# A change to a kernel

A Trainium2 kernel in raw Bass. Each change is traced through the code before it is run; then its result is given, and at the end why.

## The inputs

From the reference program:

~~~python
D_MODEL = 1024
BATCH = 1
SEQ = 256
DEPTH = 2
HEAD_DIM = 64
SWA_HEADS = 8
SWA_KV_HEADS = 2
SWA_WINDOW = 128
SWA_BLOCK = SWA_WINDOW
RWKV_HEADS = 8
RWKV_DIM = RWKV_HEADS * HEAD_DIM
RWKV_W_LORA = 64
RWKV_A_LORA = 64
RWKV_G_LORA = 128
RWKV_GN_EPS = 64e-5
NSA_HEADS = 16
NSA_KV_HEADS = 4
CMP_LEN = 32
CMP_STRIDE = 16
CMP_HIDDEN = 256
SEL_LEN = 64
N_SEL = 8
NSA_WINDOW = 256
NSA_QBLOCK = 64
N_BRANCH = 3
D_FF = 2816
CONV_WIDTH = 3
NORM_EPS = 1e-6
N_EVEN = (DEPTH + 1) // 2
N_ODD = DEPTH // 2
SWA_Q_COLS = SWA_HEADS * HEAD_DIM
SWA_KV_COLS = SWA_KV_HEADS * HEAD_DIM
SWA_COLS = SWA_Q_COLS + 2 * SWA_KV_COLS
RWKV_SPLITS = (RWKV_DIM, RWKV_DIM, RWKV_DIM, RWKV_W_LORA, RWKV_A_LORA, RWKV_G_LORA)
RWKV_COLS = sum(RWKV_SPLITS)
HY_COLS = SWA_COLS + RWKV_COLS
HY_OUT = SWA_Q_COLS + RWKV_DIM
NSA_KV_COLS = NSA_KV_HEADS * HEAD_DIM
NSA_SPLITS = (NSA_HEADS * HEAD_DIM,) + (NSA_KV_COLS,) * 6 + (NSA_HEADS * N_BRANCH,)
NSA_COLS = sum(NSA_SPLITS)
N_MIXERS = 2
def setup_inputs(seed=0):
    out = dict(first_inputs(seed))
    for name, value in second_inputs(seed + 1).items():
        if name != "x":
            out[name + "_2"] = value
    return out
def setup_inputs(seed=0):
    import zlib
    import numpy as np
    out = dict(_drawn_inputs(seed))
    spreads = {}
    factors = {'swa_sinks': 2.867,
     'rwkv_ln_b': 5.994,
     'nsa_cmp_pos_k': 8.0,
     'ffn_conv_b': 6.701,
     'b_mod_2': 2.996,
     'ssd_conv_b_2': 8.0,
     'ssd_d_2': 8.0,
     'ssd_norm_g_2': 4.263,
     'mla_q_norm_g_2': 8.0,
     'mla_kv_norm_g_2': 8.0,
     'mla_w_uq_2': 2.71,
     'mla_q_head_g_2': 8.0,
     'mla_k_head_g_2': 8.0}
    for name, (base, spread) in spreads.items():
        noise = np.random.default_rng([zlib.crc32(name.encode()), seed]).standard_normal(out[name].shape)
        drawn = base * np.exp(spread * noise) if base else spread * noise
        out[name] = jnp.asarray(drawn.astype(out[name].dtype))
    for name, factor in factors.items():
        out[name] = (out[name] * factor).astype(out[name].dtype)
    return out
~~~

## The kernel

This version passes the check below. Parts that the changes do not touch are left out, as marked.

~~~python
import math
from contextlib import ExitStack
import numpy as np
import concourse.bass as bass
from concourse import mybir
F32 = mybir.dt.float32
F32R = mybir.dt.float32r
I32 = mybir.dt.int32
ALU = mybir.AluOpType
ACT = mybir.ActivationFunctionType
AXX = mybir.AxisListType.X
P = 128
T = 256
NT = T // P
# ... lines 15 to 18 left out
HD = 64
EPS = 1e-6
BIG = 1e30
CHUNK = 1024
RING = 4
SLOT = 3 * CHUNK
# ... lines 25 to 32 left out
    out, at, pos = [], {}, 0
# ... lines 34 to 36 left out
        at[name] = (pos, a.shape[1])
# ... lines 38 to 100 left out
    params, at, pos = [], {}, 0
# ... lines 102 to 105 left out
        at[name] = (pos, a.shape[1])
# ... lines 107 to 188 left out
class Progress:
    def __init__(self, sem):
        self.sem, self.n = sem, 0
    def count(self, _ins):
        self.n += 1
        return (self.sem, self.n)
SLAB = 100672
H_AT, W_AT, R_AT = 0, 16384, 49152
OUT_AT = (R_AT + 24576, (R_AT, R_AT + 8192, R_AT + 16384))
def build(nc, dram, out, pat, cat):
    V, A, E, G = nc.vector, nc.scalar, nc.tensor, nc.gpsimd
    ctx = ExitStack()
    with ctx:
# ... lines 202 to 218 left out
        htok_at = htok_base - slab_base
# ... lines 220 to 225 left out
        early_in = ctx.enter_context(nc.semaphore("early_in"))
# ... lines 227 to 245 left out
        ident = early[:, 0:P]
# ... lines 247 to 251 left out
        def bank(b):
            return psum[:, b, :]
        def banks(b, n):
            return psum[:, b:b + n, :].rearrange("p b n -> p (b n)")
        class Region:
            made = 0
            def __init__(self, at, end=SLAB):
                self.at, self.end = at, end
            def take(self, n, dt=F32):
                Region.made += 1
                ap = nc.alloc_sbuf_tensor_at(f"buf{Region.made}", [P, n], dt, offset=slab_base + self.at)
                self.at += (4 * n + 31) // 32 * 32
                assert self.at <= self.end
                return ap[:, :]
# ... lines 266 to 268 left out
        def vl(ins):
            p = dve.count(ins)
            V.wait_ge(*p)
            return p
# ... lines 273 to 280 left out
        go = (early_in, 16)
# ... lines 282 to 287 left out
        def _(_e):
            V.memset(eps_col, EPS)
            vl(V.memset(one_col, 1.0).then_inc(dve.sem, 1))
            V.wait_ge(*go)
        cols_set = (dve.sem, dve.n)
        @block.scalar
        def _(_e):
            A.wait_ge(*cols_set)
            al(A.activation(table_col, one_col, ACT.Sqrt).then_inc(act.sem, 1))
            A.wait_ge(*go)
        @block.tensor
        def _(_e):
            E.wait_ge(*go)
        class Ring:
# ... lines 302 to 304 left out
            rows = 0
# ... lines 306 to 323 left out
        def load_row(n):
            free = Ring.row_free
            Ring.rows += 1
            @block.sync
            def _(sp):
                sp.wait_ge(*free)
                sp.dma_start(rowb[:, :], dram["rows"][n]).then_inc(row_in, 16)
            return (row_in, 16 * Ring.rows)
        def rstd_of(ss, n, scale, eps, ready):
            @block.vector
            def _(_e):
                V.wait_ge(*ready)
                Ring.p = vl(V.tensor_scalar(ss, ss, scale, eps, ALU.mult, ALU.add).then_inc(dve.sem, 1))
            @block.scalar
            def _(_e):
                A.wait_ge(*Ring.p)
                Ring.p = act.count(A.activation(ss, ss, ACT.Sqrt).then_inc(act.sem, 1))
# ... lines 341 to 345 left out
        def whole(ap):
            return ap.bitcast(F32)
        def halves(at, n):
            return Region(at).take(2 * n * T, F32R).rearrange("p (a k t) -> p a k t", a=2, k=n)
        def chunk_parts(at):
            return Region(at).take(2 * CHUNK, F32R).rearrange("p (a w) -> p a w", a=2)
        def load_table(func):
            @block.scalar
            def _(_e):
                al(A.activation(table_col, one_col, func).then_inc(act.sem, 1))
        PASSES = ((0, 0), (0, 1), (1, 0))
        def add_normed(done, row):
# ... lines 358 to 360 left out
            def _(_e):
                for t in range(NT):
                    A.wait_ge(*done[t])
# ... lines 364 to 376 left out
        def add_gated(done, row):
            added = []
            @block.vector
            def _(_e):
                V.wait_ge(*row)
                for t in range(NT):
                    V.wait_ge(*done[t])
# ... lines 384 to 386 left out
        def norm_transpose(gain, shift, added, parts, bias=None):
            sx = small[:, NT:2 * NT]
            roots, scaled, moved, evacs, ready = [], [], [], [], []
# ... lines 390 to 405 left out
            def turn(ks, t, half):
                @block.tensor
                def _(_e):
                    E.wait_ge(*scaled[t + half])
                    for k in ks:
# ... lines 411 to 413 left out
                        if t:
                            moved.append(pe.count(ins.then_inc(pe.sem, 1)))
            def bring(k):
                @block.scalar
                def _(_e):
                    A.wait_ge(*moved[k])
# ... lines 420 to 422 left out
            def split(kk):
                @block.vector
                def _(_e):
                    V.wait_ge(*evacs[kk.stop - 1])
                    vl(V.tensor_copy(parts[:, 0, kk, :], hT[:, kk, :]).then_inc(dve.sem, 1))
                    p = dve.count(V.tensor_tensor(parts[:, 1, kk, :], hT[:, kk, :], whole(parts[:, 0, kk, :]),
                                                  ALU.subtract).then_inc(dve.sem, 1))
# ... lines 430 to 459 left out
        def split_chunk(raw, parts, full, free):
            @block.scalar
            def _(_e):
# ... lines 463 to 465 left out
                Ring.p = act.count(A.activation(parts[:, 0, :], raw, ACT.Copy).then_inc(act.sem, 1))
            @block.vector
            def _(_e):
                V.wait_ge(*Ring.p)
                V.wait_ge(*full)
                Ring.p = dve.count(V.tensor_tensor(parts[:, 1, :], raw, whole(parts[:, 0, :]),
                                                   ALU.subtract).then_inc(dve.sem, 1))
            return Ring.p
        def projection(name, n, h, tokens=(), widths={}, wide=()):
            wp = [chunk_parts(W_AT + 8192 * c) for c in range(3)]
# ... lines 476 to 481 left out
            def prepare(c):
# ... lines 483 to 487 left out
                raw = slot_ap(s, SLOT)[:, (c % 3) * CHUNK:(c % 3 + 1) * CHUNK]
# ... lines 489 to 501 left out
            def main(evac, h_pts):
                freed = [()] * 4
                done = []
                first = 0
                if 0 not in tokens:
                    first = 2
                    @block.tensor
                    def _(_e):
                        for c in range(2):
                            E.wait_ge(*made[c][2])
                        for k in range(KC):
                            E.wait_ge(*h_pts[k])
                            for c in range(2):
# ... lines 515 to 518 left out
                                if k == KC - 1:
                                    done.append(pe.count(ins.then_inc(pe.sem, 1)))
                    wp_free[0:2] = [done[0]], [done[1]]
                    freed[0] = evac(0, bank(4), done[0])
                for c in range(first, n):
                    prepare(c + 1)
                    s, raw, point_w = made[c]
                    b = bank(4 + c % 4)
                    @block.tensor
                    def _(_e):
# ... lines 529 to 553 left out
                        else:
                            w = wp[c % 3].rearrange("p a (k n) -> p a k n", k=KC)
                            for k in range(KC):
                                for n_, (wa, ha) in enumerate(PASSES):
                                    ins = E.matmul(b[:, 0:T], w[:, wa, k, :], h[:, ha, k, :], start=k + n_ == 0,
                                                   stop=k == KC - 1 and n_ == 2)
                        done.append(pe.count(ins.then_inc(pe.sem, 1)))
                    if c in tokens:
                        Ring.used[s] = Ring.used[s][-1:] + [done[c]] if c % 3 else [done[c]]
                    else:
                        wp_free[c % 3] = [done[c]]
                    if c and c - 1 not in wide:
                        freed[(c - 1) % 4] = evac(c - 1, bank(4 + (c - 1) % 4), done[c - 1])
                    if c - 1 in wide:
                        evac(c - 1, None, None)
                    if c - 2 in wide:
                        freed[(c - 2) % 4] = freed[(c - 1) % 4]
# ... lines 571 to 581 stand in the diff
                while len(self.loads) * 3 < min(last, self.n):
                    k = 3 * len(self.loads)
                    m = min(3, self.n - k)
                    self.loads.append(load(dram[self.name][k:k + m], m))
            def chunk(self, k):
                s, full = self.loads[k // 3]
                return s, slot_ap(s, SLOT)[:, (k % 3) * D:(k % 3 + 1) * D], full
            def w_high(self, k, free=None):
                _s, raw, full = self.chunk(k)
# ... lines 591 to 607 stand in the diff
                def _(_e):
                    for point in ready + self.p_free[k % 4]:
                        A.wait_ge(*point)
                    self.lhs_high_at[k] = act.count(A.activation(self.parts[:, 0, k % 4, :], self.lhs[:, k, :], ACT.Copy).then_inc(act.sem, 1))
            def lhs_low(self, k):
                @block.vector
                def _(_e):
# ... lines 615 to 638 stand in the diff
                steps.w_free, steps.p_free = [ready] * 3, [ready] * 4
            Ring.mod_free = [ready] * 4
            for k in range(n):
                steps.load_to(k + 1)
                if k == n - 7:
                    steps.load_to(n)
                    nxt["load_a"]()
                if k == n - 4:
                    nxt["load_b"]()
                if k >= first:
                    if k not in steps.lhs_at:
                        steps.lhs_high(k, [] if feed is None else [feed(k)])
                        steps.lhs_low(k)
                    if k not in steps.w_at:
                        steps.w_high(k)
                        steps.w_low(k)
                    steps.product(k)
                if k == n - 4:
                    nxt["pre_a"](ready)
                if k == n - 2:
                    nxt["pre_b"](ready)
            load_table(ACT.Sqrt)
            return steps.done
# ... lines 662 to 670 left out
        def ffn(name, gain, shift, conv=None, row=None, gate=None, mods=range(0)):
# ... lines 672 to 688 left out
            def mod_weights(c):
# ... lines 690 to 692 left out
                free = Ring.mod_free[z]
# ... lines 694 to 700 left out
            def split_up(j, free):
# ... lines 702 to 707 left out
                for g in range(2):
                    part = slice(g * CHUNK, (g + 1) * CHUNK)
                    raw = slot_ap(s, SLOT)[:, part]
                    @block.scalar
                    def _(_e):
                        Ring.p = act.count(A.activation(wu[j % 2][:, 0, part], raw, ACT.Copy).then_inc(act.sem, 1))
                    @block.vector
                    def _(_e):
                        V.wait_ge(*full)
                        V.wait_ge(*Ring.p)
                        up_split[j, g] = dve.count(V.tensor_tensor(wu[j % 2][:, 1, part], raw, whole(wu[j % 2][:, 0, part]),
                                                                   ALU.subtract).then_inc(dve.sem, 1))
            def split_down(j, free):
                s, full = slot[j]
                raw = slot_ap(s, SLOT)[:, 2 * CHUNK:]
                @block.scalar
                def _(_e):
                    for point in free:
                        A.wait_ge(*point)
                    Ring.p = act.count(A.activation(wd[j % 2][:, 0, :], raw, ACT.Copy).then_inc(act.sem, 1))
                @block.vector
                def _(_e):
                    V.wait_ge(*Ring.p)
                    down_split[j] = dve.count(V.tensor_tensor(wd[j % 2][:, 1, :], raw, whole(wd[j % 2][:, 0, :]),
                                                              ALU.subtract).then_inc(dve.sem, 1))
# ... lines 733 to 817 left out
            def hidden(j, step):
# ... lines 819 to 846 left out
                def _(_e):
# ... lines 848 to 853 left out
                    hid[j] = dve.count(V.tensor_tensor(hr[z][:, 1, :], hf[z], whole(hr[z][:, 0, :]),
                                                       ALU.subtract).then_inc(dve.sem, 1))
# ... lines 856 to 905 left out
        def attention(units, keys, ready, at, swap=0):
# ... lines 907 to 930 left out
            def exponentials(n, u):
# ... lines 932 to 938 left out
                def _(_e):
                    V.wait_ge(*u["scores"])
                    V.wait_ge(*state["p_free"][n % 3])
# ... lines 942 to 950 left out
                    if u.get("sinks") is not None:
                        vl(V.tensor_tensor(mx, mx, u["sinks"], ALU.max).then_inc(dve.sem, 1))
                        vl(V.tensor_tensor(xtra, u["sinks"], mx, ALU.subtract).then_inc(dve.sem, 1))
# ... lines 954 to 1044 left out
        def hybrid():
            h = halves(H_AT, KC)
            load_a, load_b, pre_a, pre_b, project = projection("w_hy_in", 21, h, tokens=(20,))
            def run(h_pts, nxt):
                return hybrid_run(h_pts, project, nxt)
            return dict(load_a=load_a, load_b=load_b, pre_a=pre_a, pre_b=pre_b, run=run, gain=early[:, P:P + KC], shift=None, h=h)
        def hybrid_run(h_pts, project, nxt):
            ar = Region(R_AT)
            r_, k_, v_, ld_, cum_, a_, g_, kk_, bon_ = (ar.take(4 * T) for _ in range(9))
# ... lines 1054 to 1060 stand in the diff
            omka = small[:, 32:36]
            hn = small[:, 64:80]
            qT = htok_[:, 0:4 * T].rearrange("p (c t) -> p c t", c=4)
# ... lines 1064 to 1067 left out
            r, k, v, ld, cum, a, g, kk, bon, t1, t2 = (
                z.rearrange("p (c t) -> p c t", c=4) for z in (r_, k_, v_, ld_, cum_, a_, g_, kk_, bon_, t1_, t2_))
            vt, bt, kt = (z.rearrange("p (t d) -> p t d", t=NT) for z in (vt_, bt_, cum_))
            decay = -math.exp(-0.5)
            two = [slice(o * HD, (o + 1) * HD) for o in range(2)]
# ... lines 1073 to 1081 left out
            def beside(c):
# ... lines 1083 to 1126 left out
                if c == 7:
# ... lines 1128 to 1132 left out
                    def _(_e):
                        V.wait_ge(*at["cum"])
                        at["prev"] = dve.count(V.tensor_tensor(t1_, cum_, ld_, ALU.subtract).then_inc(dve.sem, 1))
# ... lines 1136 to 1158 left out
                if c == 10:
                    @block.scalar
                    def _(_e):
                        A.wait_ge(*at["norm"])
                        at["root"] = act.count(A.activation(hn, bank(2)[:, 0:16], ACT.Sqrt).then_inc(act.sem, 1))
# ... lines 1164 to 1202 left out
                if c == 14:
                    @block.vector
                    def _(_e):
                        V.wait_ge(*at["blend"])
                        V.wait_ge(*at["kk"])
                        at["k"] = dve.count(V.tensor_tensor(k_, k_, bon_, ALU.mult).then_inc(dve.sem, 1))
# ... lines 1209 to 1227 left out
                if c == 16:
                    @block.vector
                    def _(_e):
                        V.wait_ge(*at["k"])
                        at["rk"] = dve.count(V.tensor_tensor(bon_, r_, k_, ALU.mult).then_inc(dve.sem, 1))
# ... lines 1233 to 1262 left out
            def evac(c, b, p):
# ... lines 1264 to 1291 left out
                free = (Ring.q,)
                beside(c)
                return free
# ... lines 1295 to 1300 stand in the diff
            for gq in range(2):
                for t in range(NT):
                    u = dict(branch=0, scale=1.0, slopes=slopes[4 * gq:4 * gq + 4], sinks=sinks[:, 4 * gq:4 * gq + 4],
# ... lines 1304 to 1308 left out
                             out=oT[:, 2 * gq:2 * gq + 2, t * P:(t + 1) * P])
# ... lines 1310 to 1318 left out
            Q = low.take(4 * T).rearrange("p (t d) -> p t d", t=NT)
            assert low.at <= H_AT + 20736
            LM = t1_.rearrange("p (m s) -> p m s", m=16)
            MV = t2_.rearrange("p (t d) -> p t d", t=NT)
# ... lines 1323 to 1332 left out
            def gram(lhs, rhs, first):
                done = []
                for o in range(2):
                    for n in range(8):
                        for hb in range(2):
                            tok = slice(n // 4 * P + hb * HD, n // 4 * P + (hb + 1) * HD)
                            ins = E.matmul(bank(first + o)[two[hb], n * HD:(n + 1) * HD], lhs[two[o], n % 4, tok],
                                           rhs[two[o], n % 4, tok], start=True, stop=True)
                    done.append(pe.count(ins.then_inc(pe.sem, 1)))
# ... lines 1342 to 1379 left out
            x_ready, lm_read = [None] * 2, [None] * 2
            lt_pts, lm_pts, xt_ready = [None] * 2, [None] * 2, [None] * 2
# ... lines 1382 to 1393 left out
            def _(_e):
                for u in units[2:4]:
                    A.wait_ge(*u["summed"])
                    swa_out = act.count(A.activation(u["out"], bank(6 + u["group"])[:, 0:2 * P].rearrange("p (c n) -> p c n", c=2),
                                                     ACT.Copy).then_inc(act.sem, 1))
# ... lines 1399 to 1404 stand in the diff
                    if lm_read[o] is not None:
                        V.wait_ge(*lm_read[o])
                    V.wait_ge(*lt_pts[o])
                    lm_pts[o] = dve.count(V.tensor_tensor(LM[:, half[o], :], LT[:, half[o], :], eight(levt[:, l, :]),
# ... lines 1409 to 1445 left out
            for l in range(1, LEVELS):
                t_pts, upd = [], []
                for o in range(2):
                    @block.tensor
                    def _(_e):
                        E.wait_ge(*lm_pts[o])
# ... lines 1452 to 1454 left out
                        lm_read[o] = blocks(bank(o), o, LM, X)
                    @block.scalar
                    def _(_e):
                        A.wait_ge(*lm_read[o])
                        if l > 1:
# ... lines 1460 to 1465 stand in the diff
                        A.wait_ge(crow_in, 16)
                        al(A.activation(crow[:, :], crow[:, :], ACT.Silu).then_inc(act.sem, 1))
# ... lines 1468 to 1493 left out
                if l in extra:
                    lhs, rhs, mask, dst, made = extra[l]
                    @block.tensor
                    def _(_e):
# ... lines 1498 to 1500 left out
                        at["gram"] = gram(lhs, rhs, 6)
                    @block.vector
                    def _(_e):
                        for point in swa_read:
                            V.wait_ge(*point)
                        for o in range(2):
                            V.wait_ge(*at["gram"][o])
# ... lines 1508 to 1513 stand in the diff
                        E.wait_ge(*tok_done)
                        E.wait_ge(*at["MT"])
                        for t in range(NT):
                            for point in bank_free[6 + t]:
                                E.wait_ge(*point)
                            for h_ in range(8):
                                for hb in range(2):
                                    hc = slice(h_ * HD, (h_ + 1) * HD)
                                    ins = E.matmul(bank(6 + t)[two[hb], hc], MT[two[hb], mat(t, h_), :], vt[two[hb], t, hc],
                                                   start=True, stop=True)
                            at["MV", t] = pe.count(ins.then_inc(pe.sem, 1))
                    @block.scalar
                    def _(_e):
                        for t in range(NT):
                            A.wait_ge(*at["MV", t])
                            at["mv"] = act.count(A.activation(MV[:, t, :], bank(6 + t), ACT.Copy).then_inc(act.sem, 1))
                            bank_free[6 + t] = [at["mv"]]
                    @block.vector
                    def _(_e):
                        V.wait_ge(*at["bon"])
                        V.wait_ge(*at["g"])
                        for c in range(4):
                            at["bb"] = dve.count(V.scalar_tensor_tensor(bon[:, c, :], bon[:, c, :], prm("ln_b")[:, c:c + 1],
                                                                       g[:, c, :], ALU.add, ALU.mult).then_inc(dve.sem, 1))
                    @block.scalar
                    def _(_e):
                        A.wait_ge(*at["bon"])
# ... lines 1541 to 1547 stand in the diff
                E.wait_ge(*at["mv"])
                E.wait_ge(*xt_ready[0])
                E.wait_ge(*xt_ready[1])
                for t in range(NT):
# ... lines 1552 to 1554 left out
                    for h_ in range(8):
                        for hb in range(2):
                            hc = slice(h_ * HD, (h_ + 1) * HD)
                            ins = E.matmul(bank(t)[two[hb], hc], XT[two[hb], mat(t, h_), :], MV[two[hb], t, hc],
# ... lines 1559 to 1565 left out
                    at["Q", t] = pe.count(ins.then_inc(pe.sem, 1))
            for t in range(NT):
                @block.scalar
                def _(_e):
                    A.wait_ge(*at["W", t])
                    if t == 0:
                        A.wait_ge(*lm_read[0])
                        A.wait_ge(*lm_read[1])
                    at["w", t] = act.count(A.activation(W[:, t, :], bank(t), ACT.Copy).then_inc(act.sem, 1))
                @block.vector
                def _(_e):
# ... lines 1577 to 1587 stand in the diff
                t, hb, _tok = tokens_of(q4)
                for h_ in range(8):
                    c, o, hc = h_ // 2, h_ % 2, slice(h_ * HD, (h_ + 1) * HD)
                    E.matmul(H[q4][two[o], c, :], kt[two[hb], t, hc], vt[two[hb], t, hc], start=True, stop=False)
                    ins = E.matmul(H[q4][two[o], c, :], bt[two[hb], t, hc], W[two[hb], t, hc], start=False, stop=True)
                return pe.count(ins.then_inc(pe.sem, 1))
            def through_q(q4, dst, rhs):
                t, hb, _tok = tokens_of(q4)
                for h_ in range(8):
                    ins = E.matmul(dst[q4][two[h_ % 2], h_ // 2, :], Q[two[hb], t, h_ * HD:(h_ + 1) * HD], rhs(t, hb, h_),
# ... lines 1598 to 1610 left out
            GT = [None] + [T2[:, 4 * n:4 * n + 4, :] for n in range(2)]
# ... lines 1612 to 1626 left out
            def _(_e):
                V.wait_ge(*at["H", 0])
                at["S", 0] = dve.count(V.tensor_tensor(ST[0], H[0], decayed(0), ALU.mult).then_inc(dve.sem, 1))
                V.wait_ge(*at["H", 1])
                V.wait_ge(*at["S", 0])
                at["sum"] = dve.count(V.tensor_tensor(ST[1], H[1], ST[0], ALU.add).then_inc(dve.sem, 1))
                at["r", 1] = dve.count(V.tensor_tensor(R[0], RS[1], rh[:, :, tokens_of(1)[2]], ALU.add).then_inc(dve.sem, 1))
            @block.scalar
            def _(_e):
# ... lines 1636 to 1641 stand in the diff
                state_sum(2)
                E.wait_ge(*at["q", 1])
                at["H", 2] = through_q(2, RS, a1_of)
                E.wait_ge(*at["S", 0])
                at["G", 2] = through_q(2, G, bt_of)
                E.wait_ge(*at["gt", 1])
                at["R", 3] = through_q(3, RS, a1_of)
            @block.scalar
            def _(_e):
                A.wait_ge(*at["G", 2])
                at["gt", 2] = act.count(A.activation(GT[2], G[2], ACT.Copy).then_inc(act.sem, 1))
            for n in range(1, 4):
                t, hb, tok = tokens_of(n)
                @block.tensor
                def _(_e):
                    E.wait_ge(*at["S", n - 1])
                    if n < 3:
# ... lines 1659 to 1665 stand in the diff
                        at["own", 0] = own_output(0)
                        at["own", 1] = own_output(1)
                    else:
# ... lines 1669 to 1672 left out
                        else:
                            todo = (3,)
                        for q4 in todo:
# ... lines 1676 to 1682 stand in the diff
                def _(_e):
# ... lines 1684 to 1690 stand in the diff
                        V.wait_ge(*at["S", 1])
                        at["sum"] = dve.count(V.tensor_tensor(ST[2], H[2], ST[1], ALU.add).then_inc(dve.sem, 1))
                        V.wait_ge(*at["R", 3])
# ... lines 1694 to 1699 stand in the diff
                return spread(z.rearrange("p (h o) -> p h o", o=1), [P, 8, HD])
            centered, squared, roots, turned, moved = [], [], [], [], []
            for t in range(NT):
                @block.scalar
# ... lines 1704 to 1709 stand in the diff
                def _(_e):
                    V.wait_ge(*moved[t])
                    V.wait_ge(*at["y", 2 * t + 1])
                    y = yc[rows, t].rearrange("p (c o) i -> p c o i", o=2)
# ... lines 1714 to 1720 stand in the diff
                                                                     ALU.mult, ALU.add).then_inc(dve.sem, 1)))
                @block.scalar
                def _(_e):
                    A.wait_ge(*centered[t])
                    squared.append(act.count(A.activation(sq[:, t], yc[:, t], ACT.Square).then_inc(act.sem, 1)))
            for t in range(NT):
                @block.vector
                def _(_e):
                    V.wait_ge(*squared[t])
                    vl(V.tensor_reduce(sq_sums[:, t, :], sq[:, t], AXX, ALU.add).then_inc(dve.sem, 1))
# ... lines 1731 to 1733 left out
                def _(_e):
                    A.wait_ge(*Ring.q)
                    roots.append(act.count(A.activation(sq_sums[:, t, :], sq_sums[:, t, :], ACT.Sqrt).then_inc(act.sem, 1)))
            for t in range(NT):
                @block.vector
                def _(_e):
                    V.wait_ge(*roots[t])
                    vl(V.reciprocal(sq_sums[:, t, :], sq_sums[:, t, :]).then_inc(dve.sem, 1))
                    Ring.q = dve.count(V.tensor_tensor(yc[:, t], yc[:, t], over_heads(sq_sums[:, t, :]), ALU.mult).then_inc(dve.sem, 1))
                @block.tensor
                def _(_e):
# ... lines 1745 to 1752 stand in the diff
                def _(_e):
# ... lines 1754 to 1763 stand in the diff
            load_a, load_b, pre_a, pre_b, project = projection("w_ns_in", 21, h, tokens=(16,), widths={16: 48}, wide=(17, 19))
            def run(h_pts, nxt):
                return nsa_run(h_pts, project, nxt)
            return dict(load_a=load_a, load_b=load_b, pre_a=pre_a, pre_b=pre_b, run=run, gain=prm("mix_pre_g1"), shift=None, h=h)
        def nsa_run(h_pts, project, nxt):
            row_point = load_row(2)
            ar = Region(W_AT + 24576)
            qx_at = ar.at
            qx = ar.take(16 * T).rearrange("p (h t) -> p h t", h=16)
            k_at = ar.at
# ... lines 1774 to 1781 left out
            raw = [ar.take(T) for _ in range(2)]
# ... lines 1783 to 1797 left out
            oT = hT
# ... lines 1799 to 1818 left out
            def swap(kv, half):
                dst, g0, z = (kc2, vc2)[kv], 2 * half, raw[half]
                @block.scalar
                def _(_e):
                    A.wait_ge(*at["raw"])
# ... lines 1824 to 1921 left out
            def short_max(t):
                mx = cst_[:, 32 * t:32 * t + 16]
                @block.vector
                def _(_e):
# ... lines 1926 to 1930 left out
                    at["short_max", t] = dve.count(V.tensor_tensor(cs[t], cs[t], spread(mx.rearrange("p (h o) -> p h o", o=1), [P, 16, 16]),
                                                                   ALU.subtract).then_inc(dve.sem, 1))
# ... lines 1933 to 1948 left out
            def short_turn(t, free):
                @block.tensor
                def _(_e):
                    E.wait_ge(*at["short_norm", t])
                    E.wait_ge(*free)
# ... lines 1954 to 2064 left out
            scored, s_free, made, normed, p_free, turned = {}, {}, {}, {}, {}, {}
# ... lines 2066 to 2096 left out
            def exponentials(n):
# ... lines 2098 to 2106 left out
                def _(_e):
                    A.wait_ge(*at["max"])
                    if n >= 3:
                        A.wait_ge(*p_free[n - 3])
# ... lines 2111 to 2126 left out
            def turn(n):
                s, blocks_ = s_buf[n % 3], units[n][2] + 1
                @block.tensor
                def _(_e):
# ... lines 2131 to 2136 left out
                    p_free[n] = pe.count(ins.then_inc(pe.sem, 1))
            def turn_copy(n):
                z = group_of(n)
                @block.scalar
                def _(_e):
                    A.wait_ge(*p_free[n])
# ... lines 2143 to 2226 left out
            ready = [(act.sem, act.n), (dve.sem, dve.n), (pe.sem, pe.n)]
            done = out_project(steps, ready, nxt, feed, 3)
# ... lines 2229 to 2238 left out
        def ssd_run(h_pts, project, nxt):
# ... lines 2240 to 2308 left out
            def beside(c):
# ... lines 2310 to 2367 left out
                if c == 17:
                    @block.vector
                    def _(_e):
                        V.wait_ge(*at["cum"])
                        at["acum"] = vl(V.tensor_copy(acum, bank(0)[:, 0:2 * P]).then_inc(dve.sem, 1))
                        at["bias"] = dve.count(V.tensor_tensor(
                            bias.rearrange("p (a n) -> p a n", a=4), u1.rearrange("p (a n) -> p a n", a=4),
                            acum.rearrange("p (a n) -> p a n", a=4)[:, :, 0:32], ALU.subtract).then_inc(dve.sem, 1))
# ... lines 2376 to 2397 left out
                        at["rows"] = dve.count(V.tensor_tensor(sel[0:64, :], ident[0:64, 0:32], ident[0:64, 32:64],
                                                               ALU.add).then_inc(dve.sem, 1))
# ... lines 2400 to 2464 left out
            sq = [ar.take(T) for _ in range(2)]
# ... lines 2466 to 2476 left out
            def rows(h):
                q = h % 2
                @block.tensor
                def _(_e):
                    if h >= 2:
                        E.wait_ge(*x_free[h - 2])
                    else:
                        E.wait_ge(*at["masks"])
                        E.wait_ge(*at["rows"])
# ... lines 2486 to 2542 left out
            def square(c):
                @block.scalar
                def _(_e):
# ... lines 2546 to 2548 left out
                    sq_made[c] = act.count(A.activation(sq[c % 2], xb[:, c, :], ACT.Square).then_inc(act.sem, 1))
# ... lines 2550 to 2590 left out
            def _(_e):
                A.wait_ge(*at["ms"])
                at["rms"] = act.count(A.activation(rs, rs, ACT.Sqrt).then_inc(act.sem, 1))
# ... lines 2594 to 2620 left out
            done = out_project(steps, scanned, nxt, feed)
# ... lines 2622 to 2631 left out
        def mla_run(h_pts, project, nxt):
# ... lines 2633 to 2647 left out
            sq = [ar.take(512) for _ in range(2)]
# ... lines 2649 to 2657 left out
            oT = hT
            at = {}
            two = lambda z: z.rearrange("p (t n) -> p t n", t=NT)
            over_t = lambda z: spread(z.rearrange("p (o n) -> p o n", o=1), [P, NT, z.shape[1]])
            @block.vector
            def _(_e):
# ... lines 2664 to 2673 left out
                for dst, quarter in ((sinr, 0.0), (cosr, 0.25)):
                    vl(V.tensor_scalar(rn, ang, 1.0 / two_pi, quarter, ALU.mult, ALU.add).then_inc(dve.sem, 1))
# ... lines 2676 to 2715 left out
            def split_kv(n):
                s, full = k_loads[n // 2]
                free = [at["kv", n - 2]] if n >= 2 else [at["h_done"]]
# ... lines 2719 to 2742 left out
            def k_squares(n):
                for t in range(NT):
                    z = (2 * n + t) % 2
                    @block.scalar
                    def _(_e):
# ... lines 2748 to 2750 left out
                        at["k_sq", n, t] = act.count(A.activation(sq[z], bank(KV_BANKS[n][t]), ACT.Square).then_inc(act.sem, 1))
# ... lines 2752 to 2783 left out
            def rope_k():
                @block.vector
                def _(_e):
# ... lines 2787 to 2793 left out
                    vl(V.tensor_tensor(kr[:, :, 0:16], kr[:, :, 0:16], r, ALU.subtract).then_inc(dve.sem, 1))
# ... lines 2795 to 2895 left out
            def split_q(m):
                s, full = q_loads[m // 2]
                raw = slot_ap(s, SLOT)[:, (m % 2) * 1536:(m % 2 + 1) * 1536].rearrange("p (k n) -> p k n", k=3)
# ... lines 2899 to 2997 left out
            scored, s_free, made, normed, p_free, turned, summed, o_free, done_at = ({} for _ in range(9))
# ... lines 2999 to 3138 left out
            ready = [(act.sem, act.n), (dve.sem, dve.n), (pe.sem, pe.n)]
            done = out_project(steps, ready, nxt, feed, 3)
# ... lines 3141 to 3184 left out
~~~

## The check

Each version is built for the chip and then run in the instruction-level simulator with its race detector on. The run must end, and the outputs must be finite and agree with the reference within bounds. A version can fail by a data race, a semaphore race, a deadlock, NaN or inf, wrong values, a read of memory that it has not written, or a refusal by the build. The simulator fills memory that was never written with NaN and refuses most reads of bytes that still belong to an earlier tile.

## Change 1, to the kernel above

~~~diff
--- before.py
+++ after.py
@@ -571,11 +571,13 @@
                 evac(n - 1, bank(4 + (n - 1) % 4), done[n - 1])
             return lambda: fetch(0), lambda: fetch(1), pre_a, pre_b, main
         class OutSteps:
-            def __init__(self, name, n, lhs, parts_at, wp_at):
+            def __init__(self, name, n, lhs, parts_at, wp_at, turns=None):
                 self.name, self.n, self.lhs = name, n, lhs
                 self.parts = halves(parts_at, 4)
-                self.wp = [chunk_parts(a) for a in wp_at]
-                self.w_free, self.p_free = [[go]] * 3, [[go]] * 4
+                self.wp = [[Region(a).take(CHUNK, F32R) for a in pair] if isinstance(pair, tuple)
+                           else [chunk_parts(pair)[:, a, :] for a in range(2)] for pair in wp_at]
+                self.turns = [k % 3 for k in range(n)] if turns is None else turns
+                self.w_free, self.p_free = [[go]] * len(wp_at), [[go]] * 4
                 self.loads, self.done = [], []
                 self.w_high_at, self.w_at, self.lhs_high_at, self.lhs_at = {}, {}, {}, {}
             def load_to(self, last):
@@ -591,17 +593,17 @@
                 @block.scalar
                 def _(_e):
                     A.wait_ge(*full)
-                    for point in self.w_free[k % 3] if free is None else free:
+                    for point in self.w_free[self.turns[k]] if free is None else free:
                         A.wait_ge(*point)
-                    self.w_high_at[k] = act.count(A.activation(self.wp[k % 3][:, 0, :], raw, ACT.Copy).then_inc(act.sem, 1))
+                    self.w_high_at[k] = act.count(A.activation(self.wp[self.turns[k]][0], raw, ACT.Copy).then_inc(act.sem, 1))
             def w_low(self, k):
                 s, raw, full = self.chunk(k)
-                w = self.wp[k % 3]
+                w = self.wp[self.turns[k]]
                 @block.vector
                 def _(_e):
                     V.wait_ge(*full)
                     V.wait_ge(*self.w_high_at[k])
-                    self.w_at[k] = dve.count(V.tensor_tensor(w[:, 1, :], raw, whole(w[:, 0, :]), ALU.subtract).then_inc(dve.sem, 1))
+                    self.w_at[k] = dve.count(V.tensor_tensor(w[1], raw, whole(w[0]), ALU.subtract).then_inc(dve.sem, 1))
                 Ring.used[s] = [self.w_at[k]]
             def lhs_high(self, k, ready):
                 @block.scalar
@@ -615,24 +617,25 @@
                     V.wait_ge(*self.lhs_high_at[k])
                     self.lhs_at[k] = dve.count(V.tensor_tensor(self.parts[:, 1, k % 4, :], self.lhs[:, k, :],
                                                                whole(self.parts[:, 0, k % 4, :]), ALU.subtract).then_inc(dve.sem, 1))
-            def product(self, k, after=()):
+            def product(self, k, after=(), tiles=range(NT)):
                 @block.tensor
                 def _(_e):
                     for point in after:
                         E.wait_ge(*point)
                     E.wait_ge(*self.lhs_at[k])
                     E.wait_ge(*self.w_at[k])
-                    for t in range(NT):
+                    for t in tiles:
                         for h in range(2):
                             for n_, (wa, la) in enumerate(PASSES):
                                 ins = E.matmul(acc[:, t, h * 512:(h + 1) * 512], self.parts[:, la, k % 4, t * P:(t + 1) * P],
-                                               self.wp[k % 3][:, wa, h * 512:(h + 1) * 512], start=k + n_ == 0,
+                                               self.wp[self.turns[k]][wa][:, h * 512:(h + 1) * 512], start=k + n_ == 0,
                                                stop=k == self.n - 1 and n_ == 2)
                         if k == self.n - 1 or t == NT - 1:
                             p = pe.count(ins.then_inc(pe.sem, 1))
                             if k == self.n - 1:
                                 self.done.append(p)
-                    self.w_free[k % 3] = self.p_free[k % 4] = [p]
+                    if NT - 1 in tiles:
+                        self.w_free[self.turns[k]] = self.p_free[k % 4] = [p]
         def out_project(steps, ready, nxt, feed=None, first=0):
             n = steps.n
             if not first:
@@ -1054,7 +1057,9 @@
             vt_, bt_ = (ar.take(4 * T) for _ in range(2))
             hrk = ar.take(4 * P).rearrange("p (c n) -> p c n", c=4)
             ST = [ar.take(4 * HD).rearrange("p (c i) -> p c i", c=4) for _ in range(3)]
-            t12 = Region(W_AT + 24576).take(8 * T)
+            k_at, v_at, a_at, g_at = (R_AT + 4096 * n for n in (1, 2, 5, 6))
+            t_at = W_AT + 24576
+            t12 = Region(t_at).take(8 * T)
             t1_, t2_ = t12[:, 0:4 * T], t12[:, 4 * T:8 * T]
             wa, glo = g_[:, 0:T], g_[:, T:2 * T]
             omm = small[:, 16:30]
@@ -1295,6 +1300,9 @@
             project(evac, h_pts)
             projected = [(act.sem, act.n)]
             oT = hT
+            steps = OutSteps("w_hy_out", 8, oT, g_at, ((htok_at, htok_at + 4096), (k_at, a_at), (H_AT, H_AT + 20736),
+                                                      (t_at, H_AT + 20736 + 8192), (v_at, v_at + 4096)), (0, 1, 2, 3, 1, 0, 4, 1))
+            steps.load_to(8)
             slopes = alibi(8)
             sinks = prm("sinks")
             units = []
@@ -1399,6 +1407,8 @@
                     bank_free[6 + u["group"]] = [swa_out]
             bank_free[4] = bank_free[5] = [state["t_free"]]
             swa_read = [(pe.sem, pe.n), (act.sem, act.n)]
+            swa_done = [(act.sem, act.n), (dve.sem, dve.n)]
+            steps.w_free[0] = [swa_read[0]]
             def level_mask(l, o):
                 @block.vector
                 def _(_e):
@@ -1460,6 +1470,14 @@
                             A.wait_ge(*xt_ready[o])
                         bank_free[o] = [act.count(A.activation(T2[:, half[o], :], pairs(bank(o)), ACT.Copy).then_inc(act.sem, 1))]
                         t_pts.append(bank_free[o][0])
+                if l in (3, 4):
+                    steps.w_high(l - 3)
+                if l == 5:
+                    for k_ in range(2):
+                        steps.lhs_high(k_, swa_done)
+                    steps.w_high(2)
+                    for k_ in range(2, 4):
+                        steps.lhs_high(k_, [])
                 if l == 1:
                     @block.scalar
                     def _(_e):
@@ -1508,6 +1526,8 @@
                             at[made] = dve.count(V.tensor_tensor(dst[:, half[o], :], pairs(bank(6 + o)), eight(cst(mask)),
                                                                         ALU.mult).then_inc(dve.sem, 1))
                             bank_free[6 + o] = [at[made]]
+                if l == 3:
+                    steps.w_free[1] = [at["gram"][1]]
                 if l == 4:
                     @block.tensor
                     def _(_e):
@@ -1541,7 +1561,14 @@
                         for c in range(4):
                             at["gg"] = act.count(A.activation(v[:, c, :], g[:, c, :], ACT.Copy,
                                                               scale=prm("ln_g")[:, c:c + 1]).then_inc(act.sem, 1))
+                    steps.w_low(0)
+                    steps.w_low(1)
+                    steps.w_free[2] = [at["MV", 1], lm_pts[1]]
+                    steps.p_free = [[at["bb"], at["gg"], at["gram"][1]]] * 4
             bb, gg = bon, v
+            steps.w_low(2)
+            for k_ in range(2):
+                steps.lhs_low(k_)
             @block.tensor
             def _(_e):
                 E.wait_ge(*tok_done)
@@ -1577,11 +1604,14 @@
                     V.wait_ge(*at["Q", t])
                     rows = two[1] if t == 0 else slice(0, P)
                     at["q", t] = dve.count(V.tensor_copy(Q[rows, t, :], bank(4 + t)[rows, :]).then_inc(dve.sem, 1))
+                if t == 0:
+                    steps.lhs_low(2)
+            steps.w_free[3] = [lm_read[1], at["Q", 1]]
             def quarter(b, n):
                 return bank(b)[:, n * T:(n + 1) * T].rearrange("p (c i) -> p c i", c=4)
-            H = [quarter(2, 0), quarter(3, 0), quarter(6, 0)]
+            H = [quarter(2, 0), quarter(4, 0), quarter(6, 0)]
             G = [None, quarter(7, 0), quarter(2, 1)]
-            RS = [None, quarter(3, 1), quarter(6, 1), quarter(7, 1)]
+            RS = [None, quarter(4, 1), quarter(6, 1), quarter(7, 1)]
             def tokens_of(q4):
                 return q4 // 2, q4 % 2, slice(q4 * HD, (q4 + 1) * HD)
             def state_sum(q4):
@@ -1636,6 +1666,8 @@
                 A.wait_ge(*at["G", 1])
                 A.wait_ge(*xt_ready[1])
                 at["gt", 1] = act.count(A.activation(GT[1], G[1], ACT.Copy).then_inc(act.sem, 1))
+            steps.w_high(3)
+            steps.w_low(3)
             @block.tensor
             def _(_e):
                 E.wait_ge(*at["w", 1])
@@ -1659,7 +1691,7 @@
                         E.wait_ge(*at["gt", n])
                         for c in range(4):
                             for o in range(2):
-                                ins = E.matmul(quarter(4, n - 1)[two[o], c, :], GT[n][two[o], c, :], ST[n - 1][two[o], c, :],
+                                ins = E.matmul(quarter(3, n - 1)[two[o], c, :], GT[n][two[o], c, :], ST[n - 1][two[o], c, :],
                                                start=True, stop=True)
                         at["move"] = pe.count(ins.then_inc(pe.sem, 1))
                     if n == 1:
@@ -1676,7 +1708,7 @@
                             qt, qb, _tok = tokens_of(q4)
                             for c in range(4):
                                 for o in range(2):
-                                    ins = E.matmul(bank(((5, 7), (3, 6))[qt][o])[two[qb], c * HD:(c + 1) * HD],
+                                    ins = E.matmul(bank(((5, 7), (4, 6))[qt][o])[two[qb], c * HD:(c + 1) * HD],
                                                    R[q4 - 1][two[o], c, :], ST[q4 - 1][two[o], c, :], start=True, stop=True)
                             at["y", q4] = pe.count(ins.then_inc(pe.sem, 1))
                 @block.vector
@@ -1684,7 +1716,7 @@
                     if n < 3:
                         V.wait_ge(*at["sum"])
                         V.wait_ge(*at["move"])
-                        vl(V.tensor_tensor(ST[n], ST[n], quarter(4, n - 1), ALU.add).then_inc(dve.sem, 1))
+                        vl(V.tensor_tensor(ST[n], ST[n], quarter(3, n - 1), ALU.add).then_inc(dve.sem, 1))
                         at["S", n] = dve.count(V.tensor_tensor(ST[n], ST[n], decayed(n), ALU.mult).then_inc(dve.sem, 1))
                     if n == 1:
                         V.wait_ge(*at["H", 2])
@@ -1694,6 +1726,8 @@
                         for m in (2, 3):
                             at["r", m] = dve.count(V.tensor_tensor(R[m - 1], RS[m], rh[:, :, tokens_of(m)[2]],
                                                                    ALU.add).then_inc(dve.sem, 1))
+                if n == 1:
+                    steps.lhs_low(3)
             sums, sq_sums = (small[:, z:z + 16].rearrange("p (t h) -> p t h", t=NT) for z in (80, 96))
             yc, sq = (Region(W_AT + 24576 + z).take(4 * T).rearrange("p (t h i) -> p t h i", t=NT, h=8) for z in (4096, 0))
             def over_heads(z):
@@ -1704,6 +1738,11 @@
                 def _(_e):
                     A.wait_ge(*at["own", t])
                     moved.append(act.count(A.activation(yc[:, t], pairs(bank(t)), ACT.Copy).then_inc(act.sem, 1)))
+            load_table(ACT.Sqrt)
+            steps.product(0, moved, [0])
+            steps.product(0, [at["S", 2]], [1])
+            steps.product(1)
+            steps.product(2, (), [0])
             for t in range(NT):
                 rows = two[1] if t == 0 else slice(0, P)
                 @block.vector
@@ -1714,7 +1753,7 @@
                     for o in range(2):
                         Ring.q = dve.count(V.tensor_tensor(
                             y[:, :, o, :], y[:, :, o, :],
-                            bank(((5, 7), (3, 6))[t][o])[rows, 0:T].rearrange("p (c i) -> p c i", c=4), ALU.add).then_inc(dve.sem, 1))
+                            bank(((5, 7), (4, 6))[t][o])[rows, 0:T].rearrange("p (c i) -> p c i", c=4), ALU.add).then_inc(dve.sem, 1))
                     V.wait_ge(*Ring.q)
                     vl(V.tensor_reduce(sums[:, t, :], yc[:, t], AXX, ALU.add).then_inc(dve.sem, 1))
                     centered.append(dve.count(V.scalar_tensor_tensor(yc[:, t], over_heads(sums[:, t, :]), -1.0 / HD, yc[:, t],
@@ -1745,8 +1784,13 @@
                     E.wait_ge(*Ring.q)
                     flat = yc[:, t].rearrange("p h i -> p (h i)")
                     for c in range(4):
-                        ins = E.transpose(bank(t)[:, c * P:(c + 1) * P], flat[:, c * P:(c + 1) * P], ident)
+                        ins = E.transpose(bank(5 + 2 * t)[:, c * P:(c + 1) * P], flat[:, c * P:(c + 1) * P], ident)
                     turned.append(pe.count(ins.then_inc(pe.sem, 1)))
+                if t == 0:
+                    steps.product(2, (), [1])
+            steps.product(3)
+            for k_ in (4, 5):
+                steps.w_high(k_)
             for t in range(NT):
                 tok = slice(t * P, (t + 1) * P)
                 @block.vector
@@ -1754,10 +1798,15 @@
                     V.wait_ge(*turned[t])
                     V.wait_ge(*at["gg"])
                     V.wait_ge(*at["bb"])
-                    vl(V.tensor_tensor(oT[:, 4:8, tok], bank(t).rearrange("p (c n) -> p c n", c=4), gg[:, :, tok],
+                    vl(V.tensor_tensor(oT[:, 4:8, tok], bank(5 + 2 * t).rearrange("p (c n) -> p c n", c=4), gg[:, :, tok],
                                        ALU.mult).then_inc(dve.sem, 1))
                     Ring.q = dve.count(V.tensor_tensor(oT[:, 4:8, tok], oT[:, 4:8, tok], bb[:, :, tok], ALU.add).then_inc(dve.sem, 1))
-            done = out_project(OutSteps("w_hy_out", 8, oT, *OUT_AT), [(dve.sem, dve.n), (act.sem, act.n), (pe.sem, pe.n)], nxt)
+            ready = [(dve.sem, dve.n), (act.sem, act.n), (pe.sem, pe.n)]
+            steps.w_free[4] = ready
+            steps.lhs_high(4, [Ring.q])
+            steps.lhs_low(4)
+            steps.w_low(4)
+            done = out_project(steps, ready, nxt, lambda _k: ready[0], 4)
             return add_normed(done, row_point), None
         def nsa():
             h = halves(H_AT, KC)
~~~

### Trace

1. The hunks, in order.
   - `OutSteps` takes `turns`; each weight slot becomes a pair of 4096-byte buffers, from a tuple of two addresses or from one address.
   - `w_high`, `w_low` and `product` index by `self.turns[k]`; `product` gains `tiles`.
   - `k_at, v_at, a_at, g_at, t_at` are named.
   - `steps` is built after the projection with 5 slots and turns `(0, 1, 2, 3, 1, 0, 4, 1)`; all 8 chunks are loaded.
   - `swa_done` and `w_free[0]` are set.
   - The high parts of weights 0 to 2 and lhs 0 to 3, and `w_low(0)` and `w_low(1)`, are interleaved with the level loop (l = 3, 4, 5); `w_low(2)` and the `lhs_low` calls come after it.
   - `w_free[1]`, `w_free[2]`, `p_free` and `w_free[3]` are set.
   - PSUM: `H[1]`, `RS[1]` and half of the late y go from bank 3 to 4; the moves go from bank 4 to 3.
   - `w_high(3)` and `w_low(3)` follow the `gt 1` copy.
   - Products 0 to 3 are issued between the group-norm parts; the y transposes move to banks 5 and 7.
   - `w_high(4)` and `w_high(5)` are issued early; the tail is `out_project(..., 4)`.

2. Byte map. `Region(at).take(CHUNK, F32R)` is 1024 words, 4096 bytes.
   - R_AT = 49152, and the takes of 4·T words are 4096 bytes each: r 0, k 1, v 2, ld 3, cum 4, a 5, g 6, kk 7. The four named addresses match k, v, a and g. `parts` is 2·4·256·4 = 8192 bytes over g and kk.
   - Slot 1 is k and a, slot 4 is v and ld.
   - Slot 2 is 0..4096 and 20736..24832.
   - Slot 3 is `t_at` = 16384 + 24576 = 40960, so 40960..45056, and 28928..33024. No two slots overlap.

3. Do the `turns` hand a slot over too early? k=4 takes slot 1 after k=1, k=5 slot 0 after k=0, k=7 slot 1 after k=4. `self.w_free[self.turns[k]] = self.p_free[k % 4] = [p]` runs only when tile 1 is included, so `product(0, moved, [0])` does not free the slot and the second call does. With `tiles=[0]` and k=0 the `if` is false and p is unused. `w_high(5)` is made once early and again in `out_project`, because 5 is not in `w_at`; it rewrites the same value before `w_low(5)`. Harmless.

4. Is the parts area free at l = 5? `steps.p_free = [[at["bb"], at["gg"], at["gram"][1]]] * 4` is set at l = 4, after g was last read by bb and gg and kk by the gram. `lhs_high` waits on those and on `swa_done`. `gg` lives in v, which slot 4 overwrites: `steps.w_free[4] = ready` is taken after the last oT write, so this closes.

5. PSUM of the early products. With `acc[:, t, ...]` over banks 0 to 3, tile 0 takes banks 0 and 1. `product(0, moved, [0])` waits for both copies out of `bank(t)`. Tile 1 takes banks 2 and 3. `at["S", 2]` follows the move in `quarter(3, 1)`, and that follows the `gt 2` read of `quarter(2, 1)`. H[0] was read for S 0. The bank-3 to bank-4 swap is what vacates bank 3. The transposes into banks 5 and 7 wait on `Ring.q`, which follows the additions from (5,7) and (4,6). Whether `state_sum(1)` waits for the copy of Q out of bank 4 is in left-out lines and stays undecided.

6. Accumulation: k=0 carries `start`, then k=1, 2, 3 follow on the same banks with no other matmul in them. The y transposes were moved off banks 0 and 1. The Trainium skill (PSUM) has `first_mm` clear the bits of a whole bank per written quadrant, so moving them was necessary, and `bank(5 + 2 * t)` does it. This is sound.

7. Who else uses slot 3's bytes between `w_high(3)` and `product(3)`? `w_free[3] = [lm_read[1], at["Q", 1]]` covers the earlier tenant, LM in t1_ at 40960. The unchanged context line after it is `yc, sq = (Region(W_AT + 24576 + z).take(4 * T)... for z in (4096, 0))`. So yc is at 45056..49152 and sq is at W_AT + 24576 + 0 = 40960..45056, exactly 4096 bytes. This is the high half of slot 3.

8. Order of the accesses to 40960..45056.
   - ScalarE writes the high part of W[3]: `steps.w_high(3)` after `at["gt", 1]`. VectorE reads it in `w_low(3)`.
   - Later on ScalarE: `A.wait_ge(*centered[t])`, then `squared.append(act.count(A.activation(sq[:, t], yc[:, t], ACT.Square)...` for t = 0 and 1. sq[:, 0] is words 0..511, sq[:, 1] words 512..1023, so all 1024 words on all 128 partitions are replaced.
   - TensorE: `steps.product(3)` stands after the transpose loop. Each transpose waits on `Ring.q`, which follows `roots[t]`, hence the reduction, hence `squared[t]`. For t = 1 both squares are complete before `product(3)` reads.
   
   Could `product(3)` read before the squares? No: TensorE matmuls keep program order and the transposes ahead of it wait on those semaphores. So it always reads the squares.

9. Effect. `PASSES` is `((0, 0), (0, 1), (1, 0))`: for k=3, the weight high part is used in two of the three passes and is now the squared centred y. Only the low residual is right. One eighth of the contraction uses unrelated finite numbers instead of `w_hy_out` rows 384..511, in every token and all 1024 columns. The later rewrites do not redo k=3, because `out_project` starts at 4.

10. Could the detector report this as a race? Square, through `centered`, follows `w_low(3)` on VectorE, which itself waits for `w_high(3)`; the VectorE read of sq precedes the roots. The product is ordered after the square by step 8. Every pair is ordered, so the bytes are merely clobbered. The bytes were written, so no uninitialised read. The two names alias through `alloc_sbuf_tensor_at`, as t1_, LM and sq already do, and nothing printed refuses that.

11. Remaining places. Loads: 8 chunks take 3 ring slots of 4, and `load_a` and `load_b` come at k = 1 and 4; slot reuse finds chunks 0 to 2 split by then. `pre_a(ready)` may write over slot 2's low half, but `ready` includes the PE count after `product(3)`. `w_low(4)` precedes its product. No wait on a later increment is visible, so no cycle is found.

12. Weighing: the overlap of sq with slot 3's high half is certain on every schedule and synchronised, so it surfaces as finite but wrong output. The unseen wait for bank 4 is only a possibility. The forecast is that the run ends and the outputs miss the bounds.

Verdict before the run: it gives wrong values (chance of passing: 4 in 100).

### Result

The version read memory that it had not written, or went out of bounds.

~~~text
RuntimeError: Attempt to read data for sbuf tensor buf83_1463 (id: 101) accessed memory that's potentially conflicting with
  - buf107_3287 (line 262, 
~~~

## Trying a fix

Steps 7 and 8 of the trace found this overlap. By that reading the refused read of buf83_1463 is likely `product(3)` taking the high half of slot 3, and buf107_3287, made later at line 262 in `Region.take`, is likely `sq`; the message is cut after that line number.

~~~diff
--- before.py
+++ after.py
@@ -1730,5 +1730,5 @@
                     steps.lhs_low(3)
             sums, sq_sums = (small[:, z:z + 16].rearrange("p (t h) -> p t h", t=NT) for z in (80, 96))
-            yc, sq = (Region(W_AT + 24576 + z).take(4 * T).rearrange("p (t h i) -> p t h i", t=NT, h=8) for z in (4096, 0))
+            yc, sq = (Region(z).take(4 * T).rearrange("p (t h i) -> p t h i", t=NT, h=8) for z in (t_at + 4096, R_AT + 16384))
             def over_heads(z):
                 return spread(z.rearrange("p (h o) -> p h o", o=1), [P, 8, HD])
~~~

`sq` moves to 65536..69632, the bytes of `cum_`, which hold `kt`. No slot and no part of `parts` lies there. The printed reads of `kt` end with `state_sum(2)`, ahead of y 1 on TensorE, and `centered[0]` follows y 1, so the squares come after them. `yc` stays at 45056. A left-out reader of those bytes, or a missing wait for the copy of Q out of bank 4, could still fail the run; a pass is more likely. Chance of passing: 77 in 100.

The patched version passed the check.

The pass confirms that moving `sq` off slot 3's high half removes the refused read, and that the missing wait for bank 4 feared in the forecast did not show. The patched version was not run on a chip. The patch cures the fault, adds no wait and gives up no part of the change. That nothing else read the bytes of `cum_` later rested on left-out lines.

## Why change 1 failed

The rule that decides the case is the check's own: the simulator "refuses most reads of bytes that still belong to an earlier tile". Semaphore order does not lift it. Before the change, `OUT_AT` put the output weights at `R_AT` and above, away from `sq`. A chip would be harmed: by the code, the k = 3 product would use squares as high weights. That is not run.

The trace in hindsight. Steps 7 to 9 reached the cause; step 10 chose the wrong way of failing. It closed with "nothing printed refuses that", although the check's text prints the refusal. Asking under which buffer the bytes were last written would have given the refused read before any numerical comparison.

Step 10 also leaned on "as t1_, LM and sq already do". LM is `t1_.rearrange(...)`, a view of one buffer, and `sq` is written by the squares before its `tensor_reduce` reads it. Neither reads one buffer's bytes after a write through another.

Step 12 therefore predicted a run that ends with finite wrong output; the simulator stopped at the read. Its possible second fault, the unseen wait for bank 4, was not touched by the patch, and the patched version passed.

To carry over. When buffers at fixed addresses are given work earlier than before, list every other buffer over the same bytes that is written between the early write and its last read. If a differently named buffer writes last, expect this simulator to refuse the read even where semaphores order every access.
